# A change to a kernel

A Trainium2 kernel in raw Bass. Each change is traced through the code before it is run; then its result is given, and at the end why.

## The inputs

From the reference program:

~~~python
D_MODEL = 1024
BATCH = 1
SEQ = 512
DEPTH = 2
CTX_LEN = 256
GRID_W = 64
EPS = 1e-6
A_WIDTH = D_MODEL // 4
A_HEADS = 4
A_HEAD_DIM = A_WIDTH // A_HEADS
CHUNK = 128
B_WIDTH = D_MODEL // 2
B_HEADS = 4
B_V_DIM = B_WIDTH // B_HEADS
B_QK_DIM = B_V_DIM // 2
ROPE_AXIS_DIM = B_QK_DIM // 2
ROPE_THETA = 10000.0
Q_BLOCK = 128
C_WIDTH = D_MODEL // 4
C_CONV = 31
MIX_WIDTH = A_WIDTH + B_WIDTH + C_WIDTH
QK_COLS = B_HEADS * 2 * B_QK_DIM
COL_A = 0
COL_Q = COL_A + 2 * A_WIDTH
COL_K = COL_Q + QK_COLS
COL_V = COL_K + QK_COLS
COL_C = COL_V + B_WIDTH
IN_COLS = COL_C + 2 * C_WIDTH
D_FF = ((8 * D_MODEL // 3 + 127) // 128) * 128
FFN_CONV = 3
F32 = jnp.float32
HEAD_DIM = 64
A_HEADS_2 = 8
A_KV_HEADS = 2
A_GROUP = A_HEADS_2 // A_KV_HEADS
B_HEADS_2 = 8
NA_ROWS = 8
NA_COLS = 16
MLA_HEADS = 16
MLA_Q_LORA = 768
MLA_KV_LORA = 256
MLA_NOPE_DIM = 64
MLA_ROPE_DIM = 32
MLA_V_DIM = 64
D_FF_2 = 2816
CONV_WIDTH = 3
N_MOD = 6
DEEPNORM_ALPHA = (2 * DEPTH) ** 0.25
def setup_inputs(seed=0):
    out = dict(first_inputs(seed))
    for name, value in second_inputs(seed + 1).items():
        if name != "x":
            out[name + "_2"] = value
    return out
def setup_inputs(seed=0):
    import zlib
    import numpy as np
    out = dict(_drawn_inputs(seed))
    spreads = {}
    factors = {'ln_v_g': 3.447,
     'ln_v_b': 7.989,
     'b_s': 7.976,
     'q_norm_g': 6.572,
     'k_norm_g': 6.123,
     'subln_g': 2.703,
     'conv_b': 8.0,
     'ln_c_g': 4.355,
     'ln_c_b': 8.0,
     'ffn_conv_b': 5.193,
     'ctx_2': 8.0,
     'c_ctx_2': 4.069,
     'l0_q_gain_2': 8.0,
     'l0_k_gain_2': 8.0,
     'l0_rpb_2': 6.536,
     'l0_ln1_b_2': 2.817,
     'l0_conv_b_2': 8.0,
     'l0_ln2_b_2': 2.819,
     'l1_cq_gain_2': 8.0,
     'l1_ckv_gain_2': 8.0,
     'l1_w_uq_2': 5.805,
     'l1_ln1_b_2': 2.945,
     'l1_conv_b_2': 36.073,
     'l1_ln2_b_2': 2.876}
    for name, (base, spread) in spreads.items():
        noise = np.random.default_rng([zlib.crc32(name.encode()), seed]).standard_normal(out[name].shape)
        drawn = base * np.exp(spread * noise) if base else spread * noise
        out[name] = __import__('jax').numpy.asarray(drawn.astype(out[name].dtype))
    for name, factor in factors.items():
        out[name] = (out[name] * factor).astype(out[name].dtype)
    return out
~~~

## The kernel

This version passes the check below. Parts that the changes do not touch are left out, as marked.

~~~python
import math
from contextlib import ExitStack, contextmanager
import numpy as np
import concourse.bass as bass
from concourse import mybir
ALU = mybir.AluOpType
ACT = mybir.ActivationFunctionType
AX = mybir.AxisListType
F32 = mybir.dt.float32
F32R = mybir.dt.float32r
P = 128
D = 1024
DC = D // P
# ... lines 14 to 19 left out
HFF = FFC // 2
KMAX = HFF
# ... lines 22 to 65 left out
        self.t0 = None
# ... lines 67 to 69 left out
def build(nc, d, out):
    lin = []
    def add(*a, **k):
        x = Linear(*a, **k)
        x.t0 = sum(y.n for y in lin)
# ... lines 75 to 125 left out
    with ctx:
        base = nc.sbuf_base
        arena = ctx.enter_context(nc.sbuf_tensor("arena", [P, (nc.sbuf_usable_end - base - 64) // 4], F32))
        at = [(base + 31) // 32 * 32]
        def place(name, shape, dt=F32, offset=None):
            nbytes = 4 * int(np.prod(shape[1:]))
            if offset is None:
                offset = at[0]
                at[0] += (nbytes + 31) // 32 * 32
            return nc.alloc_sbuf_tensor_at(name, shape, dt, offset=offset)
        def bank(name):
# ... lines 137 to 142 left out
        BIG = place("BIG", [P, 22 * TOK])
        big = lambda c: BIG[:, c * TOK:(c + 1) * TOK]
        MH = place("MH", [P, HFF, TOK], F32R, big0)
        ML = place("ML", [P, HFF, TOK], F32R, big0 + HFF * TOK * 4)
        CQH = place("CQH", [P, 6, LAT], F32R, big0)
# ... lines 148 to 154 stand in the diff
        pt0 = at[0]
        PT = place("PT", [P, NTC, LAT])
        vt0 = at[0]
        VT = place("VT", [P, NTC, 512])
        TMP = [place(f"TMP{i}", [P, TOK]) for i in range(3)]
        CST = place("CST", [P, CONST_COLS])
# ... lines 161 to 166 left out
        LAM = place("LAM", [P, 8])
# ... lines 168 to 170 left out
        IDENT, BONES = CST[:, 0:128], CST[:, 128:130]
# ... lines 172 to 209 left out
        EXR = [place(f"EXR{i}", [P, TOK], F32, r0 + 6 * LAT * 4 + (3 + i) * TOK * 4) for i in range(3)]
        VV = HHF[:, 0:3, LAT:TOK]
        QRP = [HLF[:, 2 * i:2 * i + 2, LAT:TOK] for i in range(2)]
        VTP = [X[:, 3 * i:3 * i + 3, LAT:TOK] for i in range(2)]
        assert 12 * LAT * 4 + 4 * TOK * 4 + 6 * LAT * 4 + 6 * TOK * 4 <= 22 * TOK * 4
# ... lines 215 to 222 stand in the diff
        class S:
            hi_ready = sem("hi_ready")
            lo_ready = sem("lo_ready")
            tile_done = sem("tile_done")
            tile_free = sem("tile_free")
# ... lines 228 to 236 left out
            dve_step = sem("dve_step")
# ... lines 238 to 267 left out
            turned = sem("turned")
# ... lines 269 to 280 left out
            mix_ready = sem("mix_ready")
            s_done = sem("s_done")
            max_ready = sem("max_ready")
            exp_done = sem("exp_done")
# ... lines 285 to 292 stand in the diff
            sig_done = sem("sig_done")
            conv_done = sem("conv_done")
            ffn_conv = sem("ffn_conv")
            ffn_silu = sem("ffn_silu")
# ... lines 297 to 323 left out
        class Walk:
# ... lines 325 to 328 left out
            def seen(self, sem, n=1, lag=0):
                self.taken[sem] = self.taken.get(sem, 0) + n
                return max(self.taken[sem] - lag, 0)
            def one(self, sem, at=None):
                if at is None:
                    self.made[sem] = self.made.get(sem, 0) + 1
                    at = self.made[sem]
                self.last = (sem, at)
                return 1
        PARAMS = {}
        for li, L in enumerate(layers):
# ... lines 340 to 388 left out
        def tiles(x, body):
# ... lines 390 to 395 left out
        def attention_groups(L):
            blk, l = L["blk"], L["l"]
            halves = [slice(0, 64), slice(64, 128)]
            groups = []
            seqs = [(0, LAT, 0, NTC)] + ([(LAT, CTX, LAT // P, CTX // P)] if l == 0 else [])
            def add_group(kind, seq, **k):
                q0, nq, j0, nj = seq
# ... lines 403 to 409 left out
            elif l == 0:
                slots = ["T0", "T1", 5, "H4", "H5", "H6"]
                for p in range(4):
                    for seq in seqs:
                        add_group("plain", seq, slots=slots, maps=[(big(p), big(4) if p // 2 == e else KSW, halves[e]) for e in range(2)],
                                  v=[lambda j, p=p: VTG[:, j, 64 * (p // 2):64 * (p // 2) + 64]] * 2, rows=halves, dst=p)
                for p in range(4):
                    for seq in seqs:
                        add_group("plain" if seq[0] else "near", seq, pair=p,
                                  slots=[0, 1] + ([5 + p, 9 + p] if p else ["H7", "L7"]) + ["T0", "T1", "T2", 5],
                                  maps=[(big(6 + p), big(10 + p), halves[e]) for e in range(2)],
                                  v=[lambda j, c=64 * (2 * p + e): VTB[:, j, c:c + 64] for e in range(2)], rows=halves, dst=4 + p)
            else:
                slots = ["T0", "T1", "T2", "E0", "E1", "E2"]
                for p in range(8):
# ... lines 425 to 436 stand in the diff
                    self.steps += [(G, [u]) for u in range(NTC - 2)] if G["nq"] == LAT else [(G, [0, 1])]
                self.n = len(self.steps) + self.lag + 1
# ... lines 439 to 448 stand in the diff
                    count["act"] += act
                    count["dve"] += dve
                    r.update(act_done=count["act"], dve_done=count["dve"])
                    read.append((count["act"], count["dve"]))
                    return r
                def turn_v(p):
                    return [new("v", True, False, pair=p, j0=j0, nj=nj) for j0, nj in ((0, 4), (4, 2))]
                self.first = turn_v(0) if self.mla else []
                self.rounds = []
                for n in range(self.n):
                    m, c = n - self.lag, n - self.lag - 1
                    rr = []
                    if 0 <= m < len(self.steps):
                        G, blocks = self.steps[m]
                        chunks = [(e, j, b) for e in range(len(G["v"])) for j in range(G["nj"]) for b in range(len(blocks))]
                        size = 3 if len(chunks) == 6 else 4
                        parts = [chunks[k:k + size] for k in range(0, len(chunks), size)]
                        for k, part in enumerate(parts):
                            on_dve = k == 0 or k == 2 and m % 2 == 0
                            rr.append(("p", not on_dve, on_dve, dict(step=m, chunks=part)))
                    if 0 <= c < len(self.steps) and self.closes(c):
                        rr.insert(2, ("o", True, not self.diff, dict(step=c)))
                    rr = [new(kind, a, d, **k) for kind, a, d, k in rr]
                    for r in rr:
                        if r["kind"] == "p":
                            for e in range(2):
                                if self.diff or any(f == e for f, _, _ in r["chunks"]):
# ... lines 476 to 483 stand in the diff
            def closes(self, n):
                return self.steps[n][1][-1] % 2 == 1
            def side(self, n, e):
                return 2 * (self.base["steps"] + n) + e
            def sides_end(self):
# ... lines 489 to 494 stand in the diff
            def slot_turned(self, n, e):
                m = n - len(self.steps[n][0]["slots"]) // 2
                return self.turned[m, e] if m >= 0 else 0
            def half_of(self, n):
                return self.base["halves"] + sum(self.closes(m) for m in range(n))
            def ring_cols(self, n):
                blocks = self.steps[n][1]
                at = 256 * (self.half_of(n) % 2) + P * (blocks[0] % 2)
                return slice(at, at + P * len(blocks))
            def out_cols(self, n):
                G, blocks = self.steps[n]
                at = G["q0"] + P * (blocks[-1] - 1)
                return slice(at, at + 256)
            def scores(self, n, e, b=0):
                G, blocks = self.steps[n]
                nk = G["nj"] * P
# ... lines 511 to 514 left out
            def probs(self, n, e, b=0):
                G, blocks = self.steps[n]
                nk = G["nj"] * P
                ex = self.slot(n, e)
                if self.mla:
                    return ex[:, 0:nk].rearrange("p (h k) -> p h k", h=2)
                return ex[:, b * nk:(b + 1) * nk]
# ... lines 522 to 524 left out
        def sum_col(n, e, b=0, k=1):
            at = 8 + 4 * (n % 2) + 2 * e + b
            return ATT[:, at:at + k]
        def inverse_col(n, e, b=0, k=1):
            at = 16 + 4 * (n % 4) + 2 * e + b
            return ATT[:, at:at + k]
# ... lines 531 to 538 stand in the diff
            out = []
            for e in range(2):
                k = [i for i, c in enumerate(r["chunks"]) if c[0] == e]
                if k:
                    out.append((e, sorted({r["chunks"][i][1] for i in k}), k[0]))
# ... lines 544 to 547 left out
        def _(sp):
            w = Walk(sp)
            def load(x, j, t):
                slot = t % 2
# ... lines 552 to 562 left out
                for c, m in pieces:
                    sp.dma_start(RAW[slot][:, 0:x.kc, at:at + m], rows[:, :, c:c + m]).then_inc(S.slab_landed[slot], 16)
# ... lines 565 to 577 left out
            for li, L in enumerate(layers):
# ... lines 579 to 586 left out
                sp.wait_ge(S.tile_done, L["w_out"].t0 + 1)
# ... lines 588 to 598 left out
        def _(pool):
# ... lines 600 to 625 left out
                                   QR[p // 2][64 * (p % 2):64 * (p % 2) + 64, :].rearrange("p (a n) -> p a n", a=2))\
                        .then_inc(S.qrp_landed[p % 2], 16)
            def attention(A):
                if A.mla:
                    for p in range(2):
# ... lines 631 to 644 stand in the diff
                        load_bias(G["pair"] + 1)
                    if A.mla and n % 4 == 1 and 1 <= n // 4 < 7:
                        p = n // 4 + 1
                        pool.wait_ge(S.hd_ready, p // 2 + 1)
                        pool.wait_ge(S.s_done, A.side(4 * (p - 1), 0))
# ... lines 650 to 660 left out
            for li, L in enumerate(layers):
                blk, l = L["blk"], L["l"]
                if li:
# ... lines 664 to 666 left out
                    if blk == 1 and l == 0:
                        up = layers[li - 1]["ffn"][1][0]
                        pool.wait_ge(S.tile_done, up.t0 + up.n)
# ... lines 670 to 672 left out
                    pool.wait_ge(S.tile_done, dn.t0 + dn.n)
# ... lines 674 to 709 left out
        def _(pe):
# ... lines 711 to 713 left out
            def mm(o, a, b, start, stop):
                return pe.matmul(o, a, b, start=start, stop=stop)
            def tile(t, kc, toks, hi, lo, out=None):
                slot = t % 2
# ... lines 718 to 778 left out
            def turn_tokens(j0, n, first):
                pe.wait_ge(S.x_landed[j0 > 0], 16 * first)
                rs_read()
                for j in range(j0, j0 + n):
                    if before := w.seen(S.in_copied, 1, 2):
                        pe.wait_ge(S.in_copied, before)
# ... lines 785 to 792 left out
            def norm(groups, toks, center, chunk, full=True, summed=False):
                rs_read()
                def statistics(n, grp):
                    e, cols, _ = norm_cols(n, toks, full)
                    if before := w.seen(S.std_ready, 1, 1):
                        pe.wait_ge(S.std_ready, before)
# ... lines 799 to 818 left out
                def broadcast(n):
                    e, _, rs = norm_cols(n, toks, full)
                    pe.wait_ge(S.rs_ready, w.seen(S.rs_ready))
                    if before := w.seen(S.rs_free, 1, 1):
                        pe.wait_ge(S.rs_free, before)
# ... lines 824 to 834 left out
            def turn_chunks(batches):
                rs_read()
                for b in batches:
                    if before := w.seen(S.turn_free, 1, 2):
                        pe.wait_ge(S.turn_free, before)
# ... lines 840 to 843 left out
                    last.then_inc(S.turned, w.one(S.turned))
# ... lines 845 to 847 left out
            def rope(chunks):
                pe.wait_ge(S.rope_landed, 48 * (li + 1))
                for c in chunks:
                    pe.wait_ge(S.rope_in, w.seen(S.rope_in))
                    if before := w.seen(S.rot_free, 1, 1):
                        pe.wait_ge(S.rot_free, before)
                    mm(AUX[:, 0:LAT], ROT[:], big(c)[:, 0:LAT], True, True).then_inc(S.rot_done, w.one(S.rot_done))
            def attention(A, L):
# ... lines 856 to 859 left out
                        pe.wait_ge(S.pt_dve, r["bank_dve"])
                def turn(r):
                    bank_free(r)
                    bank = turn_bank(r)
# ... lines 864 to 878 stand in the diff
                            j = r["j0"] + k
                            last = pe.transpose(bank[:, k * P:(k + 1) * P], VV[:, j // 2, P * (j % 2):P * (j % 2) + P], IDENT)
                    last.then_inc(S.t_done, 1)
                def scores(n, part):
                    G, blocks = A.steps[n]
                    ring = 2 if A.mla else 3
                    at = G["q0"] + blocks[0] * P
                    for e in range(2):
                        if part == 0 and A.side(n, e) >= ring:
                            pe.wait_ge(S.exp_done, A.side(n, e) - ring + 1)
                    if not A.mla:
                        for e in range(2):
                            qt, kt, rows = G["maps"][e]
                            ps = PS[(2 * n + e) % 3]
                            nk = G["nj"] * P
# ... lines 894 to 903 left out
                    if part == 0 and u == 0:
                        pe.wait_ge(S.qrp_landed[p % 2], 32 * (p // 2 + 1))
                        pe.wait_ge(S.tile_free, L["heads"][p][1].t0 + 1)
# ... lines 907 to 919 left out
                def values(r):
                    G, blocks = A.steps[r["step"]]
                    bank_free(r)
                    pe.wait_ge(S.pt_ready, A.copied[r["step"]][0])
                    pe.wait_ge(S.pt_dve, A.copied[r["step"]][1])
# ... lines 925 to 929 left out
                    last.then_inc(S.t_done, 1)
                def step(r):
                    (values if r["kind"] == "o" else turn)(r)
# ... lines 933 to 937 left out
                for n in range(A.n):
                    rr = A.rounds[n]
                    for r in rr[:2]:
                        step(r)
                    if n in A.tiles:
# ... lines 943 to 953 stand in the diff
            pe.wait_ge(S.const_landed, 16)
            pe.wait_ge(S.ones_ready, 1)
            def turn_rows(n):
                rows = ROW_TILES[n][0]
                pe.wait_ge(S.param_landed[n % 2], rows_landed(n))
                if n:
                    pe.wait_ge(S.par_copied, n)
                pe.transpose(AUX[:, 512:512 + rows], PSTG[n % 2][0:rows, :], IDENT[0:rows, 0:rows]).then_inc(S.par_turned, w.one(S.par_turned))
            turn_rows(0)
            for li, L in enumerate(layers):
# ... lines 964 to 973 left out
                if blk == 0:
                    pe.wait_ge(S.lam_in, w.seen(S.lam_in))
                    mm(AUX[:, 0:2], ONES[0:64, 0:1].to_broadcast([64, P]), LAM[0:64, 0:2], True, True).then_inc(S.lam_done, w.one(S.lam_done))
# ... lines 977 to 1004 left out
                if blk == 0:
                    pe.wait_ge(S.tile_free, L["w_in"].t0 + 20)
# ... lines 1007 to 1016 left out
                    for c in range(2):
                        if before := w.seen(S.gate_free, 1, 1):
                            pe.wait_ge(S.gate_free, before)
# ... lines 1020 to 1033 left out
                elif l == 0:
                    pe.wait_ge(S.tile_free, L["w_in"].t0 + 18)
# ... lines 1036 to 1043 left out
                else:
                    linear(L["w_in"], HH, HL, None, S.h_ready)
                    pe.wait_ge(S.tile_free, L["w_in"].t0 + 9)
                    norm([(0, 1)], TOK, False, lambda c: RCK[:, c, :])
                    norm([range(6)], LAT, False, lambda c: RCQ[:, c, :])
                    def rotate(src, n):
# ... lines 1050 to 1052 left out
                        mm(AUX[:, at:at + LAT], ROTM[:], src, True, True).then_inc(S.rot_done, w.one(S.rot_done))
# ... lines 1054 to 1058 left out
                    for c, x in enumerate(L["heads"][0]):
                        linear(x, *((CQH, CQL) if c == 0 else (CKH, CKL)))
                        pe.wait_ge(S.tile_free, L["q_rope"].t0 + c + 1)
                        rotate(QR[c][:, :], c + 1)
                    pe.wait_ge(S.tile_free, L["q_rope"].t0 + 4)
# ... lines 1064 to 1067 left out
                pe.wait_ge(S.tile_free, L["w_out"].t0 + 8)
# ... lines 1069 to 1077 left out
                pe.wait_ge(S.tile_free, L["ffn"][1][1].t0 + 8)
# ... lines 1079 to 1081 left out
            for j in range(LAT // P):
                if before := w.seen(S.out_copied, 1, 2):
                    pe.wait_ge(S.out_copied, before)
# ... lines 1085 to 1089 left out
        def _(act):
# ... lines 1091 to 1097 left out
            def split(t, s, kc):
                slot = s % 2
                act.wait_ge(S.slab_landed[slot], 16 * slabs_of[t])
                if t >= 2:
                    act.wait_ge(S.tile_done, t - 1)
                act.activation(SPH[slot][:, 0:kc, :], RAW[slot][:, 0:kc, :], ACT.Copy).then_inc(S.hi_ready, 1)
            def split_next(t):
                split(t + 1, t + 1, kc_of[t + 1])
# ... lines 1106 to 1132 left out
            def norm(groups, toks, chunk, dim, center=False, full=True, summed=False):
                def root():
                    e, cols, std = norm_cols(w.made.get(S.std_ready, 0), toks, full)
                    if before := w.seen(S.rs_done, 1, 2):
                        act.wait_ge(S.rs_done, before)
                    act.wait_ge(*w.last)
                    act.activation(std, cols, ACT.Sqrt, scale=1.0 / dim, bias=EPSB).then_inc(S.std_ready, w.one(S.std_ready))
                for grp in groups:
# ... lines 1141 to 1158 left out
                    for c in grp:
                        if center:
                            act.wait_ge(S.centered, w.seen(S.centered))
                        if before := w.seen(S.sq_used, 1, 2):
                            act.wait_ge(S.sq_used, before)
                        slot = w.made.get(S.sq_ready, 0) % 2
# ... lines 1165 to 1179 left out
            def read_turns(dsts, n):
                for dst, cnt in dsts:
                    act.wait_ge(S.turned, w.seen(S.turned))
# ... lines 1183 to 1187 left out
            def attention(A, L):
                def read_turn(r):
                    act.wait_ge(S.t_done, r["n"] + 1)
                    bank = turn_bank(r)
                    if r["kind"] == "p":
                        m = r["step"]
                        at = A.ring_cols(m)
                        size = at.stop - at.start
                        for e, js, k in strips(r):
                            src = bank[:, k * P:k * P + len(js) * size].rearrange("p (j n) -> p j n", n=size)
                            last = act.activation(PTR[:, NTC * e + js[0]:NTC * e + js[-1] + 1, at], src, ACT.Copy)
                    elif r["kind"] == "v":
                        p, j0, nj = r["pair"], r["j0"], r["nj"]
                        last = act.activation(VTP[p % 2][:, j0 // 2:(j0 + nj) // 2, :],
                                              bank[:, 0:nj * P].rearrange("p (a n) -> p a n", n=256), ACT.Copy)
                    else:
                        c, cols = A.steps[r["step"]][0]["dst"], A.out_cols(r["step"])
                        last = act.activation(big(c)[:, cols] if A.diff else HH[:, c, cols], bank[:, 0:256], ACT.Copy)
                    last.then_inc(S.pt_ready, 1)
                def exps(n, e):
                    G, blocks = A.steps[n]
                    if G["kind"] != "near" and A.slot_turned(n, e):
                        act.wait_ge(S.t_done, A.slot_turned(n, e))
                    act.wait_ge(S.max_ready, A.side(n, e) + 1)
                    for b in range(len(blocks)):
                        ex, ps, top, total = A.probs(n, e, b), A.scores(n, e, b), top_col(n, e, b), sum_col(n, e, b)
                        if G["kind"] == "near":
                            act.activation(ex[:, 0:LAT], ex[:, 0:LAT], ACT.Exp, bias=top, accum_out=total)
                            last = act.activation(ex[:, LAT:TOK], ps[:, LAT:TOK], ACT.Exp, bias=top, accum_out=ctx_sum(n, e))
                        else:
                            last = act.activation(ex, ps, ACT.Exp, bias=top, accum_out=total)
# ... lines 1219 to 1224 stand in the diff
                    elif x.name == "k_nope":
                        act.activation(KN[p % 2][:, :], STAT[:, 0:TOK], ACT.Copy).then_inc(S.tile_free, 1)
                    else:
                        act.activation(VV, STAT[:, 0:TOK].rearrange("p (a n) -> p a n", a=3), ACT.Copy).then_inc(S.tile_free, 1)
                for r in A.first:
                    read_turn(r)
                for n in range(A.n):
                    rr = [r for r in A.rounds[n] if r["act"]]
                    early = [r for r in rr if r in A.rounds[n][:2]]
                    if n < len(A.steps):
# ... lines 1235 to 1247 stand in the diff
            act.wait_ge(S.eps_ready, 1)
            for t in range(2):
                split(t, t, kc_of[t])
            w.last = (S.hi_ready, 2)
            for li, L in enumerate(layers):
# ... lines 1253 to 1274 left out
                if blk == 0:
                    act.wait_ge(S.lam_done, w.seen(S.lam_done))
                    act.wait_ge(*w.last)
                    act.activation(LAM[:, 2:4], AUX[:, 0:2], ACT.Exp).then_inc(S.lam_exp, w.one(S.lam_exp))
# ... lines 1279 to 1424 left out
        def _(dve):
# ... lines 1426 to 1452 left out
            def sum_squares(grp, toks, chunk, dim, center):
                def add(k):
# ... lines 1455 to 1468 left out
            def reciprocal(toks, full):
                dve.wait_ge(S.std_ready, w.seen(S.std_ready))
                _, _, rs = norm_cols(w.taken[S.std_ready] - 1, toks, full)
                dve.wait_ge(*w.last)
                dve.reciprocal(rs, rs).then_inc(S.rs_ready, w.one(S.rs_ready))
# ... lines 1474 to 1494 left out
            def make_h(toks, normed, which, A, B, before=None):
# ... lines 1496 to 1500 left out
                for c in range(DC):
# ... lines 1502 to 1505 left out
                    if normed is not None:
                        dve.wait_ge(*w.last)
                        dve.tensor_tensor(t[:, 0:toks], src, normed[:, 0:toks], ALU.mult)\
                            .then_inc(S.dve_step, w.one(S.dve_step))
# ... lines 1510 to 1512 left out
                    for n, (a, k) in enumerate(sp):
                        done = S.h_mid if n == len(sp) - 1 else S.dve_step
                        dve.wait_ge(*w.last)
                        dve.tensor_scalar(t[:, a:a + k], src[:, a:a + k], A(n, c), B(n, c), ALU.mult, ALU.add)\
                            .then_inc(done, w.one(done))
# ... lines 1518 to 1525 left out
            def rope(chunks, rows=slice(0, P), tabs=(COS, SIN), src=big, at=0, tmp=TMP[0]):
                for c in chunks:
# ... lines 1528 to 1533 left out
                    dve.tensor_tensor(x, x, tabs[0][rows, 0:LAT], ALU.mult).then_inc(S.dve_step, w.one(S.dve_step))
                    dve.wait_ge(*w.last)
                    dve.tensor_tensor(x, x, tmp[rows, 0:LAT], ALU.add).then_inc(S.dve_step, w.one(S.dve_step))
            def attention(A, L):
                def read_turn(r):
                    dve.wait_ge(S.t_done, r["n"] + 1)
                    bank = turn_bank(r)
                    if r["kind"] == "p":
                        at = A.ring_cols(r["step"])
                        size = at.stop - at.start
                        for e, js, k in strips(r):
                            src = bank[:, k * P:k * P + len(js) * size].rearrange("p (j n) -> p j n", n=size)
                            last = dve.tensor_copy(PTR[:, NTC * e + js[0]:NTC * e + js[-1] + 1, at], src)
                    else:
                        dve.wait_ge(S.pt_ready, r["act_done"])
                        c, cols = A.steps[r["step"]][0]["dst"], A.out_cols(r["step"])
                        last = dve.tensor_tensor(HL[:, c, cols], bank[:, 0:256], HH[:, c, cols].bitcast(F32), ALU.subtract)
                    last.then_inc(S.pt_dve, 1)
                def maxima(n):
                    G, blocks = A.steps[n]
                    u = blocks[0]
                    if G["kind"] == "near" and u == 0:
                        dve.wait_ge(S.bias_landed[G["pair"] % 2], 64 * (G["pair"] // 2 + 1))
                    for e in range(2):
                        dve.wait_ge(S.s_done, A.side(n, e) + 1)
                        if G["kind"] == "near":
                            if A.slot_turned(n, e):
                                dve.wait_ge(S.t_done, A.slot_turned(n, e))
                            ex, ps = A.probs(n, e), A.scores(n, e)
                            b = BIAS[G["pair"] % 2][e][:, (6 - 2 * u) * 64:(6 - 2 * u) * 64 + LAT]
                            ctx_top, all_top = ATT[:, 32 + e:33 + e], ATT[:, 34 + e:35 + e]
                            dve.tensor_reduce(ctx_top, ps[:, LAT:TOK], AX.X, ALU.max).then_inc(S.dve_step, w.one(S.dve_step))
                            dve.wait_ge(*w.last)
                            dve.tensor_tensor_reduce(out=ex[:, 0:LAT], in0=ps[:, 0:LAT], in1=b, scale=1.0, scalar=ctx_top,
                                                     op0=ALU.add, op1=ALU.max, accum_out=all_top)\
                                .then_inc(S.bias_free, w.one(S.bias_free))
                            dve.wait_ge(*w.last)
                            dve.tensor_scalar(top_col(n, e), all_top, -1.0, None, ALU.mult).then_inc(S.max_ready, 1)
                        elif len(blocks) == 2:
                            nk = G["nj"] * P
                            both = PS[(2 * n + e) % 3][:, 0:2 * nk].rearrange("p (b k) -> p b k", b=2)
                            dve.tensor_reduce(top_col(n, e, 0, 2), both, AX.X, ALU.max, negate=True).then_inc(S.max_ready, 1)
# ... lines 1576 to 1612 stand in the diff
                    dve.wait_ge(*w.last)
                    dve.memset(TMP[2][:, 0:T], 0.0).then_inc(S.dve_step, w.one(S.dve_step))
                if summed:
                    dve.wait_ge(*w.last)
                    dve.memset(TMP[0][:, 0:T], 0.0).then_inc(S.dve_step, w.one(S.dve_step))
                def evac(j, t, s):
                    dve.wait_ge(S.tile_done, t + 1)
                    sp = spans(T)
                    for n, (a, k) in enumerate(sp):
# ... lines 1622 to 1625 left out
                        done = S.tile_free if last else S.dve_step
                        dve.scalar_tensor_tensor(out=xc, in0=LIN[s % 2][:, a:a + k], scalar=g, in1=xc, op0=ALU.mult, op1=ALU.add)\
                            .then_inc(done, w.one(done, t + 1 if last else None))
                    if summed:
                        done = S.mean_in if j == DC - 1 else S.dve_step
                        dve.wait_ge(*w.last)
                        dve.tensor_tensor(TMP[0][:, 0:T], TMP[0][:, 0:T], X[:, j, 0:T], ALU.add)\
                            .then_inc(done, w.one(done))
                    if squared:
                        done = S.sq_added if j == DC - 1 else S.dve_step
                        dve.wait_ge(S.sq_part, w.seen(S.sq_part))
                        dve.wait_ge(*w.last)
                        dve.tensor_tensor(TMP[2][:, 0:T], TMP[2][:, 0:T], TMP[(s - x.t0) % 2][:, 0:T], ALU.add)\
                            .then_inc(done, w.one(done))
                linear(x, evac)
            dve.memset(LAM[:], EPS).then_inc(S.eps_ready, w.one(S.eps_ready))
# ... lines 1642 to 1645 left out
            for li, L in enumerate(layers):
# ... lines 1647 to 1657 left out
                if blk == 0:
                    dve.wait_ge(*w.last)
                    dve.tensor_tensor(LAM[:, 0:1], par(li, "lq1"), par(li, "lk1"), ALU.mult)\
                        .then_inc(S.dve_step, w.one(S.dve_step))
# ... lines 1662 to 1666 left out
                    dve.tensor_tensor(LAM[:, 4:5], LAM[:, 3:4], LAM[:, 2:3], ALU.subtract)\
                        .then_inc(S.dve_step, w.one(S.dve_step))
# ... lines 1669 to 1671 left out
                    dve.tensor_scalar(LAM[:, 5:6], LAM[:, 4:5], -lam_init, None, ALU.add)\
                        .then_inc(S.dve_step, w.one(S.dve_step))
                if l == 0 or blk == 0:
                    dve.wait_ge(*w.last)
                    dve.tensor_scalar(par(li, "kg"), par(li, "kg"), 0.125, None, ALU.mult).then_inc(S.dve_step, w.one(S.dve_step))
                def modulation(raw, m0, m1, which, done):
                    part, r = PARAMS[li][0]["b"]
                    for n in range(2):
                        dve.wait_ge(*w.last)
                        dve.tensor_tensor(MOD[:, n, m0:m1], raw.rearrange("p (m v) -> p v m", v=2)[:, n, :], PCOL[:, part, r + m0:r + m1], ALU.add)\
                            .then_inc(S.dve_step, w.one(S.dve_step))
                    dve.wait_ge(*w.last)
                    for k in which:
                        for n in range(2):
                            sc = MOD[:, n, 24 * k + 8:24 * k + 16]
                            step = done if k == which[-1] and n == 1 else S.dve_step
                            dve.wait_ge(*w.last)
                            if blk == 0:
                                pt, r = PARAMS[li][0][("g1", "g2")[k]]
                                dve.scalar_tensor_tensor(out=MUL[:, k, n, :], in0=sc, scalar=1.0, in1=PCOL[:, pt, r:r + 8], op0=ALU.add, op1=ALU.mult)\
                                    .then_inc(step, w.one(step))
                            else:
                                dve.tensor_scalar(MUL[:, k, n, :], sc, 1.0, None, ALU.add).then_inc(step, w.one(step))
# ... lines 1695 to 1715 left out
                if blk == 0:
                    taps = [(k, c) for c in range(2) for k in range(CONV) ]
                    width = CONVW if l == 0 else LAT
                    def conv_steps(j):
                        if j == 0:
                            dve.wait_ge(S.bias_filled, 32)
                            dve.wait_ge(*w.last)
                            dve.memset(YP[:], 0.0).then_inc(S.dve_step, w.one(S.dve_step))
                        if j in (2, 3):
# ... lines 1725 to 1728 left out
                            for n, (a, k) in enumerate(sp):
                                o = PAD + a + (PAD if n else 0)
                                dve.wait_ge(*w.last)
                                dve.tensor_tensor(YP[:, c, o:o + k], big(16 + c)[:, a:a + k], big(18 + c)[:, a:a + k], ALU.mult)\
                                    .then_inc(S.dve_step, w.one(S.dve_step))
                        if j >= 4:
                            todo = taps[4 * (j - 4):4 * (j - 4) + 4]
                            for k, c in todo:
# ... lines 1737 to 1739 left out
                                if k == 0:
                                    dve.wait_ge(*w.last)
                                    dve.tensor_scalar(acc, y, wk, par(li, "cb", c), ALU.mult, ALU.add)\
                                        .then_inc(S.dve_step, w.one(S.dve_step))
                                else:
                                    dve.wait_ge(*w.last)
                                    dve.scalar_tensor_tensor(out=acc, in0=y, scalar=wk, in1=acc, op0=ALU.mult, op1=ALU.add)\
                                        .then_inc(S.dve_step, w.one(S.dve_step))
# ... lines 1748 to 1752 left out
                    for c in range(2):
                        sp = spans(T)
                        for n, (a, k) in enumerate(sp):
# ... lines 1756 to 1758 left out
                            done = S.mean_in if last else S.dve_step
                            dve.tensor_copy(big(16 + c)[:, a:a + k], CACC[:, c, o:o + k]).then_inc(done, w.one(done))
                    dve.wait_ge(*w.last)
                    dve.memset(SM[:, 14:15], 0.0).then_inc(S.conv_done, w.one(S.conv_done))
                    def affine(gn, bn, done):
                        def apply(grp, RS):
                            for n, c in enumerate(grp):
                                dve.wait_ge(*w.last)
                                dve.tensor_tensor(big(c)[:, 0:T], big(c)[:, 0:T], RS[:, 0:T], ALU.mult)\
                                    .then_inc(S.dve_step, w.one(S.dve_step))
                                dve.wait_ge(*w.last)
                                dve.tensor_scalar(big(c)[:, 0:T], big(c)[:, 0:T], par(li, gn, n), par(li, bn, n), ALU.mult, ALU.add)\
                                    .then_inc(done, w.one(done))
                        return apply
                    norm([(16, 17)], T, big, 256, affine("cg", "cbb", S.silu_in), True)
                    dve.wait_ge(S.tile_free, L["w_in"].t0 + 20)
# ... lines 1775 to 1785 left out
                    for c in range(2):
                        dve.wait_ge(S.gate_done, w.seen(S.gate_done))
                        nj = T // P
# ... lines 1789 to 1814 left out
                    def sub(grp, RS):
                        c = grp[0]
                        dve.wait_ge(*w.last)
                        dve.tensor_tensor(big(c)[:, 0:T], big(c)[:, 0:T], RS[:, 0:T], ALU.mult)\
                            .then_inc(S.dve_step, w.one(S.dve_step))
# ... lines 1820 to 1904 left out
                for half in range(2):
                    up, dn = L["ffn"][half]
                    f0 = half * HFF
                    def gate_or_val(j, t, s):
# ... lines 1909 to 1911 left out
                        if j % 2 == 0:
# ... lines 1913 to 1917 left out
                            for k, da, sa in ((0, 1, 0), (2, 0, 1)):
                                sp = spans(T)
                                dve.wait_ge(*w.last)
                                for n, (a, m) in enumerate(sp):
                                    last = k == 2 and n == len(sp) - 1
                                    done = S.ffn_conv if last else S.dve_step
# ... lines 1924 to 1976 left out
~~~

## The check

Each version is built for the chip and then run in the instruction-level simulator with its race detector on. The run must end, and the outputs must be finite and agree with the reference within bounds. A version can fail by a data race, a semaphore race, a deadlock, NaN or inf, wrong values, a read of memory that it has not written, or a refusal by the build. The simulator fills memory that was never written with NaN and refuses most reads of bytes that still belong to an earlier tile.

## Change 1, to the kernel above

~~~diff
--- before.py
+++ after.py
@@ -148,7 +148,6 @@
         CQL = place("CQL", [P, 6, LAT], F32R, big0 + 6 * LAT * 4)
         CKH = place("CKH", [P, 2, TOK], F32R, big0 + 12 * LAT * 4)
         CKL = place("CKL", [P, 2, TOK], F32R, big0 + 12 * LAT * 4 + 2 * TOK * 4)
-        raw0 = at[0]
         RAW = [place(f"RAW{i}", [P, KMAX, P]) for i in range(2)]
         SPH = [place(f"SPH{i}", [P, KMAX, P], F32R) for i in range(2)]
         SPL = [place(f"SPL{i}", [P, KMAX, P], F32R) for i in range(2)]
@@ -215,8 +214,6 @@
         PS = [bank(f"PS{i}") for i in range(4)]
         LIN = PS[0:2]
         STAT, AUX = PS[2], PS[3]
-        DIAG = [nc.alloc_sbuf_tensor_at(f"DIAG{i}", [P, KMAX - DC, P], F32, offset=at0 + DC * P * 4)
-                for i, at0 in enumerate((raw0, raw0 + KMAX * P * 4, raw0 + 2 * KMAX * P * 4, raw0 + 3 * KMAX * P * 4))]
         biasd = nc.dram_tensor("bias_rows", (64, 120 * 64), F32, kind="Internal").ap()
         def sem(name):
             return ctx.enter_context(nc.semaphore(name))
@@ -285,8 +282,9 @@
             t_done = sem("t_done")
             pt_ready = sem("pt_ready")
             pt_dve = sem("pt_dve")
-            r_ready = sem("r_ready")
-            diag_ready = sem("diag_ready")
+            r_pool = sem("r_pool")
+            pool_weighed = sem("pool_weighed")
+            dve_weighed = sem("dve_weighed")
             qrp_landed = [sem("qrp_landed0"), sem("qrp_landed1")]
             sub_in = sem("sub_in")
             rope_free = sem("rope_free")
@@ -425,12 +423,12 @@
                     add_group("mla", seqs[0], slots=slots, pair=p, rows=halves, dst=p,
                               v=[lambda j, p=p, e=e: VTP[p % 2][:, j // 2, P * (j % 2) + 64 * e:P * (j % 2) + 64 * e + 64] for e in range(2)])
             return groups
-        before = dict(steps=0, rounds=0, act=0, dve=0, halves=0)
+        before = dict(steps=0, rounds=0, act=0, dve=0, halves=0, pool=0, weighed=0)
         read = [(0, 0), (0, 0)]
         class Attention:
             def __init__(self, L):
                 self.diff, self.mla = L["blk"] == 0, L["blk"] == 1 and L["l"] == 1
-                self.lag = 2
+                self.lag = 3 if self.diff else 2
                 self.base = dict(before)
                 self.steps = []
                 for G in attention_groups(L):
@@ -439,10 +437,18 @@
                 self.tiles = {}
                 if self.mla:
                     for n in range(len(self.steps)):
-                        if n % 4 < 3 and n // 4 < 7:
-                            self.tiles[n] = L["heads"][n // 4 + 1][n % 4]
+                        if n % 4 > 0 and n // 4 < 7:
+                            self.tiles[n] = L["heads"][n // 4 + 1][n % 4 - 1]
                 count = dict(rounds=before["rounds"], act=before["act"], dve=before["dve"])
                 self.turned, self.copied = {}, {}
+                self.by_pool, self.by_dve = [], []
+                pool_n, dve_n = before["pool"], before["weighed"]
+                for G, _ in self.steps:
+                    pool_n += 2 if G["kind"] == "near" else 1
+                    dve_n += 0 if G["kind"] == "near" else 1
+                    self.by_pool.append(pool_n)
+                    self.by_dve.append(dve_n)
+                before.update(pool=pool_n, weighed=dve_n)
                 def new(kind, act, dve, **k):
                     r = dict(kind=kind, n=count["rounds"], act=act, dve=dve, bank_act=read[-2][0], bank_dve=read[-2][1], **k)
                     count["rounds"] += 1
@@ -476,8 +482,8 @@
                                     self.turned[m, e] = r["n"] + 1
                             self.copied[m] = r["act_done"], r["dve_done"]
                     self.rounds.append(rr)
-                    if self.mla and n < len(self.steps) and n % 4 == 3 and n // 4 < 7:
-                        self.rounds[-1] += turn_v(n // 4 + 1)
+                    if self.mla and 0 < n < len(self.steps) and n % 4 == 0:
+                        self.rounds[-1] += turn_v(n // 4)
                 self.end = dict(count)
                 before.update(steps=before["steps"] + len(self.steps), rounds=count["rounds"], act=count["act"], dve=count["dve"],
                               halves=self.half_of(len(self.steps)))
@@ -489,6 +495,8 @@
                 return self.side(len(self.steps), 0)
             def step(self, n):
                 return self.base["steps"] + n
+            def weighed_by_pool(self, n, e):
+                return e == 0 or self.steps[n][0]["kind"] == "near"
             def slot(self, n, e):
                 slots = self.steps[n][0]["slots"]
                 return SLOTS[slots[(2 * n + e) % len(slots)]]
@@ -531,8 +539,6 @@
         def ctx_sum(n, e, k=1):
             at = 36 + 2 * (n % 2) + e
             return ATT[:, at:at + k]
-        def scaled_eye(n, e, b):
-            return DIAG[2 * e + b][:, n % 3, :]
         for L in layers:
             L["attention"] = Attention(L)
         def strips(r):
@@ -631,14 +637,14 @@
                         pool.wait_ge(S.hd_ready, 1)
                         rope_pair(p)
                 for n, (G, blocks) in enumerate(A.steps):
-                    pool.wait_ge(S.r_ready, A.step(n) + 1)
-                    if n >= 3:
-                        pool.wait_ge(S.t_done, max(A.turned[n - 3, e] for e in range(2)))
+                    nk = G["nj"] * P
                     for e in range(2):
-                        for b in range(len(blocks)):
-                            r = inverse_col(n, e, b)
-                            last = pool.tensor_scalar(scaled_eye(n, e, b), IDENT, r, None, ALU.mult)
-                    last.then_inc(S.diag_ready, 1)
+                        if A.weighed_by_pool(n, e):
+                            pool.wait_ge(S.r_pool, A.by_pool[n] - (1 if G["kind"] == "near" and e == 0 else 0))
+                            for b in range(len(blocks)):
+                                ex = A.slot(n, e)[:, b * nk:(b + 1) * nk]
+                                last = pool.tensor_scalar(ex, ex, inverse_col(n, e, b), None, ALU.mult)
+                            last.then_inc(S.pool_weighed, 1)
                     if G["kind"] == "near" and blocks == [0] and G["pair"] < 3:
                         if G["pair"]:
                             pool.wait_ge(S.bias_free, 8 * G["pair"])
@@ -864,15 +870,19 @@
                     if r["kind"] == "p":
                         m = r["step"]
                         nk = A.steps[m][0]["nj"] * P
-                        pe.wait_ge(S.diag_ready, A.step(m) + 1)
+                        sides = {e for e, _, _ in r["chunks"]}
+                        if A.diff:
+                            pe.wait_ge(S.dve_weighed, A.by_dve[m])
+                        elif A.steps[m][0]["kind"] == "near":
+                            pe.wait_ge(S.pool_weighed, A.by_pool[m] - (0 if 1 in sides else 1))
+                        else:
+                            if 0 in sides:
+                                pe.wait_ge(S.pool_weighed, A.by_pool[m])
+                            if 1 in sides:
+                                pe.wait_ge(S.dve_weighed, A.by_dve[m])
                         for k, (e, j, b) in enumerate(r["chunks"]):
                             at = b * nk + j * P
-                            o = bank[:, k * P:(k + 1) * P]
-                            if A.diff:
-                                mm(o, A.slot(m, 0)[:, at:at + P], scaled_eye(m, 0, b), True, False)
-                                last = mm(o, A.slot(m, 1)[:, at:at + P], scaled_eye(m, 1, b), False, True)
-                            else:
-                                last = mm(o, A.slot(m, e)[:, at:at + P], scaled_eye(m, e, b), True, True)
+                            last = pe.transpose(bank[:, k * P:(k + 1) * P], A.slot(m, e)[:, at:at + P], IDENT)
                     else:
                         pe.wait_ge(S.tile_free, L["heads"][r["pair"]][2].t0 + 1)
                         for k in range(r["nj"]):
@@ -943,11 +953,15 @@
                         x = A.tiles[n]
                         hi, lo = (CQH, CQL) if x.kc == 6 else (CKH, CKL)
                         tile(x.t0, x.kc, x.toks[0], hi, lo, STAT)
+                    if A.mla:
+                        for r in rr[2:]:
+                            step(r)
                     if n + 1 < len(A.steps):
                         for part in range(2):
                             scores(n + 1, part)
-                    for r in rr[2:]:
-                        step(r)
+                    if not A.mla:
+                        for r in rr[2:]:
+                            step(r)
                 pe.wait_ge(S.exp_done, A.sides_end())
                 pe.wait_ge(S.pt_ready, A.end["act"])
                 pe.wait_ge(S.pt_dve, A.end["dve"])
@@ -1219,6 +1233,7 @@
                     last.then_inc(S.exp_done, 1)
                 def read_tile(n):
                     x, p = A.tiles[n], n // 4 + 1
+                    split_next(x.t0)
                     act.wait_ge(S.tile_done, x.t0 + 1)
                     if x.name == "q_nope":
                         act.activation(QN[p % 2][:, :], STAT[:, 0:LAT], ACT.Copy, scale=MLA_SCALE).then_inc(S.tile_free, 1)
@@ -1235,13 +1250,15 @@
                         exps(n, 0)
                     for r in early:
                         read_turn(r)
-                    if n in A.tiles:
-                        split_next(A.tiles[n].t0)
-                        read_tile(n)
                     if n < len(A.steps):
                         exps(n, 1)
                     for r in rr:
-                        if r not in early:
+                        if r not in early and r["kind"] != "v":
+                            read_turn(r)
+                    if n in A.tiles:
+                        read_tile(n)
+                    for r in rr:
+                        if r["kind"] == "v":
                             read_turn(r)
                 act.wait_ge(S.pt_ready, A.end["act"])
                 w.last = (S.exp_done, A.sides_end())
@@ -1576,37 +1593,68 @@
                         else:
                             dve.tensor_reduce(top_col(n, e), A.scores(n, e), AX.XY if A.mla else AX.X, ALU.max, negate=True)\
                                 .then_inc(S.max_ready, 1)
-                def inverses(n):
+                def invert(n, e):
                     G, blocks = A.steps[n]
                     k = len(blocks)
-                    dve.wait_ge(S.exp_done, A.side(n, 1) + 1)
-                    total = sum_col(n, 0, 0, 4).rearrange("p (e b) -> p e b", e=2)[:, :, 0:k]
-                    inverse = inverse_col(n, 0, 0, 4).rearrange("p (e b) -> p e b", e=2)[:, :, 0:k]
+                    dve.wait_ge(S.exp_done, A.side(n, e) + 1)
+                    total, inverse = sum_col(n, e, 0, k), inverse_col(n, e, 0, k)
                     if G["kind"] == "near":
-                        dve.tensor_tensor(total[:, :, 0], total[:, :, 0], ctx_sum(n, 0, 2), ALU.add).then_inc(S.dve_step, w.one(S.dve_step))
+                        dve.tensor_tensor(total, total, ctx_sum(n, e), ALU.add).then_inc(S.dve_step, w.one(S.dve_step))
                         dve.wait_ge(*w.last)
+                    done = S.r_pool if A.weighed_by_pool(n, e) else S.dve_step
+                    dve.reciprocal(inverse, total).then_inc(done, w.one(done))
+                def weigh(n):
+                    G, blocks = A.steps[n]
+                    nk, k = G["nj"] * P, len(blocks)
+                    invert(n, 1)
+                    if G["kind"] == "near":
+                        return
+                    dve.wait_ge(*w.last)
                     if A.diff:
-                        dve.reciprocal(inverse, total).then_inc(S.dve_step, w.one(S.dve_step))
-                        dve.wait_ge(*w.last)
-                        dve.tensor_scalar(inverse_col(n, 1, 0, k), inverse_col(n, 1, 0, k), LAM[:, 5:6], None, ALU.mult).then_inc(S.r_ready, 1)
-                    else:
-                        dve.reciprocal(inverse, total).then_inc(S.r_ready, 1)
+                        dve.tensor_scalar(inverse_col(n, 1, 0, k), inverse_col(n, 1, 0, k), LAM[:, 5:6], None, ALU.mult)\
+                            .then_inc(S.dve_step, w.one(S.dve_step))
+                        return
+                    for b in range(k):
+                        ex = A.slot(n, 1)[:, b * nk:(b + 1) * nk]
+                        last = dve.tensor_scalar(ex, ex, inverse_col(n, 1, b), None, ALU.mult)
+                    last.then_inc(S.dve_weighed, 1)
+                def subtract_maps(n):
+                    G, blocks = A.steps[n]
+                    nk = G["nj"] * P
+                    dve.wait_ge(S.pool_weighed, A.by_pool[n])
+                    for b in range(len(blocks)):
+                        p0, p1 = (A.slot(n, e)[:, b * nk:(b + 1) * nk] for e in range(2))
+                        last = dve.scalar_tensor_tensor(out=p0, in0=p1, scalar=inverse_col(n, 1, b), in1=p0, op0=ALU.mult, op1=ALU.add)
+                    last.then_inc(S.dve_weighed, 1)
                 maxima(0)
                 for n in range(A.n):
                     rr = [r for r in A.rounds[n] if r["dve"]]
                     early = [r for r in rr if r in A.rounds[n][:2]]
                     if 1 <= n <= len(A.steps):
-                        inverses(n - 1)
+                        weigh(n - 1)
                     for r in early:
                         read_turn(r)
+                    if A.mla:
+                        for r in rr:
+                            if r not in early:
+                                read_turn(r)
                     if n in A.tiles:
                         t = A.tiles[n].t0
                         split(t + 1, (t + 1) % 2, kc_of[t + 1])
+                    if n < len(A.steps):
+                        if A.mla:
+                            invert(n, 0)
                     if n + 1 < len(A.steps):
                         maxima(n + 1)
-                    for r in rr:
-                        if r not in early:
-                            read_turn(r)
+                    if n < len(A.steps):
+                        if not A.mla:
+                            invert(n, 0)
+                    if A.diff and 1 <= n <= len(A.steps):
+                        subtract_maps(n - 1)
+                    if not A.mla:
+                        for r in rr:
+                            if r not in early:
+                                read_turn(r)
                 w.last = (S.pt_dve, A.end["dve"])
             def residual(x, which, T, summed=False, squared=False):
                 if squared:
~~~

### Trace

1. Hunks in order.
- `raw0` and `DIAG` (SBUF aliases over `RAW`/`SPH`) go.
- `r_ready`, `diag_ready` become `r_pool`, `pool_weighed`, `dve_weighed`.
- `before` gains `pool`, `weighed`; `lag` is 3 for diff.
- MLA `tiles` move from n%4 in 0..2 to 1..3; counters `by_pool`, `by_dve` appear.
- `turn_v(p)` moves from round 4p-1 to 4p.
- `weighed_by_pool` in, `scaled_eye` out.
- Pool scales `A.slot(n, e)` in place; its `t_done` wait goes.
- PE transposes slots with `IDENT` after `pool_weighed`/`dve_weighed`.
- PE, MLA: `rr[2:]` precedes `scores(n + 1)`.
- ACT: `read_tile` (with `split_next`) follows the late reads; "v" reads come last.
- DVE: `invert`, `weigh`, `subtract_maps`, new order.

2. Counters. `invert` raises `r_pool` for e=0 always, for e=1 when near, in the order (0,0), (0,1), (1,0). The first diff step gives `by_pool`=1; a near step after count c gives c+2, and Pool waits c+1 for e=0, c+2 for e=1. `dve_weighed` rises once per non-near step, from `weigh` or, for diff, `subtract_maps`. PE's waits use the same numbers. The removed `t_done` wait guarded only `DIAG`.

3. Does the slot chain hold? `exps` writes and raises `exp_done`; `invert` waits `side(n, e) + 1`; Pool waits `r_pool`; PE waits `pool_weighed` or `dve_weighed`; the next `exps` on the slot waits `slot_turned`, in `maxima` for near. `subtract_maps` waits `pool_weighed >= by_pool[n]` before touching `p0`. The sum p0·inv0 + p1·inv1·`LAM[:, 5:6]` equals the old two-matmul sum. Pool operands are SBUF; the bodies of `slot` targets (`SLOTS`) are left out. Each link has its wait.

4. Does `subtract_maps(n - 1)` read the scaled `inverse_col(n - 1, 1)` too early? `weigh` ends on `.then_inc(S.dve_step, ...)` with no wait after it, and the Trainium skill (VectorE: DVE Perf Modes) says a same-engine read-after-write needs a semaphore. Diff step 0: Pool's scale follows `r_pool`=1, raised in trip 0, so `pool_weighed` says nothing about trip 1's multiply. Between them in trip n stands `maxima(n + 1)`, with `s_done >= side(n + 1, e) + 1`. PE's `scores(n + 1)` runs in round n after `rr[:2]`, which turns step n-3 and waits only for DVE trips up to n-1. It waits `exp_done >= side(n+1,1) - 2`, that is `exps(n, 1)`, which waits `max_ready` from trip n-1. No order arises there.

5. `invert(n, 0)` waits `exp_done >= side(n, 0) + 1`; `exps(n, 0)` waits `max_ready` (trip n-1) and `slot_turned`, rounds earlier. For diff it holds no `w.last` wait. `read_turn` waits `t_done` of this round's early transposes, whose `bank_free` names readers two records back: for `rr[0]` these lie in round n-1. For `rr[1]`, read by ACT, `read[-2]` is also from round n-1. Trip 1, with no rounds yet (lag 3): multiply on column 16+2=18 of `ATT`, `maxima(2)`, `invert(1, 0)`, then `subtract_maps(0)` reads column 18 as its scalar. The waits are `s_done`, `exp_done >= 3`, `pool_weighed >= 1`; none descends from the multiply's `dve_step`. The same skill notes that one intervening DVE op removed such staleness when measured, and three intervene here; but no semaphore orders the pair. On the last trip, n = len(steps), `maxima` and `invert` are skipped: only the early copies of step n-3 intervene. This pair is an unordered write and read, met in layer 0, where `blk == 0`.

6. Correction check on step 5: could the multiply be ordered by `exps(1, 0)`? It waits `max_ready >= side(1,0)+1`, raised by `maxima(1)` in trip 0, before `weigh(0)`. `scores(2)` e=1 waits `exps(1, 1)`, needing `max_ready` side 3, also trip 0. All precede the multiply, so the finding stands.

7. Column rings. `sum_col` repeats every 2 steps: `exps(n + 2, 0)` overwrites what `invert(n, 0)` read in trip n; it waits `max_ready` from `maxima(n + 2)` in trip n+1. In trip n+1 `weigh(n)` executes `dve.wait_ge(*w.last)` on the reciprocal of `invert(n, 1)`, issued after `invert(n, 0)`, before that `maxima`. For near steps `weigh` returns early, yet `invert` and `maxima` both wait on `w.last`. `inverse_col` repeats every 4: `invert(n + 4, 0)` in trip n+4 follows trip n+3's early read of step n's transposes (lag 3), which waited on Pool through `dve_weighed`. These reuses are covered, the first with the waits quoted.

8. Does lag 3 deadlock diff? The diff slot list is left out. With six slots, `exps(n, 0)` waits for step n-3's transposes, all in PE round n. There are 6 chunks, two parts; with "o" inserted at 2 both parts are in `rr[:2]`, ahead of `scores(n + 1)`. Part 0 is read by DVE, part 1 by ACT after `exps(n, 0)`. PE's part 1 waits on readers of round n-1 only, so `exps(n, 0)` is released. `dve_weighed` for step n-3 comes from trip n-2. For context steps (4 chunks, one part) `insert(2, ...)` appends. With eight or more slots the waits are looser; four would cycle, which the printed lines cannot decide.

9. Lag 2, plain: round n turns step n-2, weighed by DVE in trip n-1 and Pool after trip n-2. Both come earlier, so no cycle.

10. MLA. Tiles for pair p run at 4p-3, 4p-2, 4p-1; `scores(4p)` in round 4p-1 waits `tile_free` for `heads[p][1]`, read at ACT trip 4p-2. The v tile is read at the end of ACT trip 4p-1; `turn_v(p)` in round 4p waits its `tile_free`. Last: n=28 gives `turn_v(7)`, tile n=27 gives `heads[7][2]`. `VTP[p % 2]` was last read for step 4p-5, closed in round 4p-2, before the PE's "v" turns. PE round n: `rr[2:]` needs ACT's early reads, which follow `exps(n, 0)` only; `scores(n + 1)` with ring 2 needs `exps(n, 1)`. DVE's `invert(n, 0)` precedes `maxima(n + 1)`. In round 4p the "v" turns wait on ACT's late reads, after `exps(n, 1)`, whose `max_ready` came in trip n-1. The body of `tile` and DVE's `split` are left out. No cycle shows in the printed lines.

11. Weighing. Counters, operands and values agree; SBUF use does not grow. The one pair without a semaphore is the `LAM` multiply on `inverse_col(0, 1)` against its scalar read in `subtract_maps(0)`, missing on every schedule and reached in the first attention. A deadlock from a short slot list is only possible. The forecast is a data race on `ATT`; a pass would need the intervening VectorE instructions to count as order.

Verdict before the run: it fails with a data race (chance of passing: 30 in 100).

### Result

The version failed with a data race.

~~~text
RaceCondition: Single-core race (core 0)
READ(ATT_79) without proper synchronization with prior op WRITE(ATT_79) which is DVE instruction #236, but this READ is only synchronized with DVE instructions through #235.
Prior Instruction I-27744 : DVE TensorScalarPtr wait:S[dve_step]>=119 out=[dt.float32@ATT_79_set+18:[[48, 128], [1, 1]]] in=[dt.float32@ATT_79_set+18:[[48, 128], [1, 1]], dt.float32@LAM_77_set+5:[[8, 128], [1, 1]]] op0=AluOpType.mult reverse0=False op1=AluOpType.bypass reverse1=False apply_transpose=False is_tensor_scalar_addr=False is_scalar_tensor_tensor=False is_tensor_tensor_scan=False negate_second_output=False  update:S[dve_step]++1
Current Instruction I-27752 : DVE TensorScalarPtr wait:S[pool_weighed]>=1 out=[dt.float32@TMP0_67_set:[[768, 128], [1, 768]]] in=[dt.float32@TMP1_68_set:[[768, 128], [1, 768]], dt.float32@ATT_79_set+18:[[48, 128], [1, 1]], dt.float32@TMP0_67_set:[[768, 128], [1, 768]]] op0=AluOpType.mult reverse0=False op1=AluOpType.add reverse1=False apply_transpose=False is_tensor_scalar_addr=False is_scalar_tensor_tensor=True is_tensor_tensor_scan=False negate_second_output=False  update:S[dve_weighed]++1
~~~

## Trying a fix

Steps 4 and 5 found it: WRITE #236 on `ATT` +18 is the `LAM` multiply, I-27752 the scalar read in `subtract_maps(0)`, waiting only for `pool_weighed` >= 1. The repair tried here waits for the multiply's `dve_step`; at the read, that leaves `maxima` and `invert` unheld.

~~~diff
--- before.py
+++ after.py
@@ -1623,4 +1623,5 @@
                     nk = G["nj"] * P
                     dve.wait_ge(S.pool_weighed, A.by_pool[n])
+                    dve.wait_ge(S.dve_step, w.made[S.dve_step])
                     for b in range(len(blocks)):
                         p0, p1 = (A.slot(n, e)[:, b * nk:(b + 1) * nk] for e in range(2))
~~~

After the multiply, the diff `maxima` raises `max_ready` and `invert(n, 0)` raises `r_pool`, so `w.made[S.dve_step]` still names the multiply, 120 for step 0. On the last trip the same holds. The instruction is already issued, so the wait cannot lock. What remains is a fault hidden so far: a short diff slot list under lag 3, or a pair in the near or MLA parts. Those weigh less than the closed race. Chance of passing: 77 in 100.

The patched version passed the check.

The run confirms that a wait for the multiply's own `dve_step` count ends the race and that lag 3 does not deadlock in the simulator; the patched version was not run on a chip. The patch cures the fault and keeps the whole change. It gives up only the freedom to start `subtract_maps` before the multiply completes. A wait at the end of `weigh`'s diff branch would serve too, but would also hold `maxima`.

## Why change 1 failed

The rule comes from the message: a VectorE read of what VectorE wrote needs synchronization that reaches the write, here a wait. Before the change, this multiply raised `r_ready`, and its reader, Pool, awaited that count.

The Trainium skill (VectorE: DVE Perf Modes) measured that one intervening DVE op removes the stale read, and at least one stands between here on every trip, so likely only the checker objects (chip not run).

The trace in hindsight. Step 5 decided it, naming column 18 and both instructions. One of its asides does not hold: `n = len(steps)` is not the last trip, since trips run to `len(steps) + lag`, but the last with `subtract_maps`. Step 4 is false in "`side(n+1,1) - 2`, that is `exps(n, 1)`": the value is 2n+1, met by `exps(n, 0)`. Step 6 is false in "`scores(2)` e=1 waits `exps(1, 1)`": 5-3+1 = 3 is met by `exps(1, 0)`, needing `max_ready >= 3`. Neither slip alters the finding, as that count comes from trip 0. Steps 3, 8 and 10 rested on left-out lines (`SLOTS`, the diff group, `tile`, DVE's `split`). The result settles that intervening DVE ops do not count for the checker. The possible deadlock from a short slot list is absent: the patched version passed.

To carry over. When a reader moves onto the engine that writes its operand, check that some wait before the read descends from that write or a later compute instruction of the engine, or that an explicit drain stands between; a wait on another engine's work that does not itself follow the write gives no such order.
